# A change to a kernel

A Trainium2 kernel in raw Bass. Each change is traced through the code before it is run; then its result is given, and at the end why.

## The inputs

From the reference program:

~~~python
D_MODEL = 1024
BATCH = 1
SEQ = 512
DEPTH = 1
DEC_BATCH = 1
DEC_SEQ = 64
PAST_LEN = 512
CHUNK = 64
Q_BLOCK = 128
EPS = 1e-6
SSM_HEADS = 16
SSM_HEAD_DIM = 64
SSM_INNER = SSM_HEADS * SSM_HEAD_DIM
SSM_GROUPS = 2
SSM_STATE = 128
CONV_W = 4
CONV_DIM = SSM_INNER + 2 * SSM_GROUPS * SSM_STATE
SB_HEADS = 8
SB_HEAD_DIM = 64
SB_INNER = SB_HEADS * SB_HEAD_DIM
MEM_LEN = 256
MEM_HEADS = 4
MEM_HEAD_DIM = D_MODEL // MEM_HEADS
MOE_GROUPS = 4
EXPERTS_PER_GROUP = 4
N_EXPERTS = MOE_GROUPS * EXPERTS_PER_GROUP
TOP_K_INNER = 2
D_FF_EXPERT = 512
IN_SIZES = (SSM_INNER, CONV_DIM, SSM_HEADS, SB_INNER, SB_INNER, SB_INNER, D_MODEL, D_MODEL)
IN_COLS = sum(IN_SIZES)
kernel_name = "hybrid_ssd_stickbreak_hmoe_stream_step"
~~~

The reference program's inputs, by name, type and shape:

~~~text
x_prompt: float32 [1, 512, 1024]
x_sample: float32 [1, 64, 1024]
cache_sb_k: float32 [1, 1, 512, 8, 64]
cache_sb_v: float32 [1, 1, 512, 8, 64]
state_ssm: float32 [1, 1, 16, 64, 128]
state_conv: float32 [1, 1, 3, 1536]
cache_mem_k: float32 [1, 1, 256, 4, 256]
cache_mem_v: float32 [1, 1, 256, 4, 256]
mem_prompt: float32 [1, 256, 1024]
norm_mix: float32 [1, 1024]
w_in: float32 [1, 1024, 6160]
conv_w: float32 [1, 4, 1536]
conv_b: float32 [1, 1536]
dt_bias: float32 [1, 16]
a_log: float32 [1, 16]
d_skip: float32 [1, 16]
ssm_norm: float32 [1, 1024]
w_ssm_br: float32 [1, 1024, 1024]
w_sb_br: float32 [1, 512, 1024]
w_out: float32 [1, 1024, 1024]
norm_mem_q: float32 [1, 1024]
norm_mem_kv: float32 [1, 1024]
w_mem_q: float32 [1, 1024, 1024]
w_mem_kv: float32 [1, 1024, 2048]
w_mem_o: float32 [1, 1024, 1024]
norm_ffn: float32 [1, 1024]
w_group_router: float32 [1, 1024, 4]
w_expert_router: float32 [1, 1024, 16]
w_gate_e: float32 [1, 16, 1024, 512]
w_up_e: float32 [1, 16, 1024, 512]
w_down_e: float32 [1, 16, 512, 1024]
norm_final: float32 [1024]
~~~

## The kernel

This version passes the check below. Parts that the changes do not touch are left out, as marked.

~~~python
from contextlib import ExitStack
import numpy as np
import concourse.bass as bass
from concourse import mybir
F32 = mybir.dt.float32
F32R = mybir.dt.float32r
U32 = mybir.dt.uint32
BF16 = mybir.dt.bfloat16
ACT = mybir.ActivationFunctionType
ALU = mybir.AluOpType
AX = mybir.AxisListType
P = 128
D = 1024
KD = D // P
LP, LS = 512, 64
T = LP + LS
CH = [(0, 128), (128, 128), (256, 128), (384, 128), (512, 64)]
NC_ = len(CH)
# ... lines 19 to 22 left out
NE, FF, TOPG, EPG = 16, 512, 4, 4
CONV_C = 12
EPS = 1e-6
TS = NC_ * P
CAP = NC_ * P
BIG = 1.0e30
# ... lines 29 to 35 stand in the diff
        self.nc, self.words, self.at, self.count = nc, words, 0, 0
        self.base = -(-nc.sbuf_base // 32) * 32
        self.offset, self.twin = {}, {}
    def mark(self):
        return self.at
    def back(self, at):
        self.at = at
    def flat(self, n, dtype=F32):
        n += -n % 8
        self.count += 1
        t = self.nc.alloc_sbuf_tensor_at(f"buf{self.count}", [P, n * (1 if dtype is F32 else 2)], dtype,
                                         offset=self.base + 4 * self.at)
        self.offset[t.name] = (self.base + 4 * self.at, n)
        self.at += n
        assert self.at <= self.words, (self.at, self.words)
        return t
    def view(self, *shape):
        return shaped(self.flat(int(np.prod(shape))), shape)
    def half(self, *shape):
        return shaped(self.flat((int(np.prod(shape)) + 1) // 2, BF16), shape)
# ... lines 56 to 64 left out
        return bass.AP(tensor=self.twin[name], offset=ap.offset, ap=ap.ap)
# ... lines 66 to 72 left out
def bc(ap, shape):
    return ap.to_broadcast(list(shape))
def encoder_step(nc, I, O):
    ctx = ExitStack()
    with ctx:
        sem_names = []
        def sem(name):
            assert name not in sem_names
            sem_names.append(name)
            return ctx.enter_context(nc.semaphore(name))
        WORDS = 53200
        A = Arena(nc, WORDS)
        r32 = A.rounded
        ps = ctx.enter_context(nc.psum_tensor("ps", [P, 8 * 512], F32))
        bank = lambda b, n=1: ps[:, b * 512:(b + n) * 512]
# ... lines 88 to 93 left out
        X = A.view(NC_, D)
# ... lines 95 to 97 left out
        HT, HT_F, HT_END = A.guarded(KD, T)
        IDENT = A.view(P)
# ... lines 100 to 103 left out
        VT = A.view(100)
# ... lines 105 to 107 left out
        RI = A.view(24)
# ... lines 109 to 111 left out
        G_MIX, G_MKV, G_SSM, G_MQ, G_FFN = (VT[:, 8 * i:8 * i + 8] for i in range(5))
# ... lines 113 to 115 left out
        ring = A.mark()
        RAW = [A.view(WT) for _ in range(NRAW)]
        HI = [A.view(WT) for _ in range(NHI)]
        A.back(ring)
        MSLOT = [A.view(WT) for _ in range(6)]
# ... lines 121 to 130 stand in the diff
        spot = A.mark()
        A.back(base)
        HI_MO = [A.view(WT)]
        A.back(spot - KD * ML)
        HI_MO.append(A.view(WT))
        YSBT = A.view(4, T)
        mix = A.mark()
        VEC = A.view(P)
        CTXR = A.view(P)
        KR = A.view(NC_, 512)
# ... lines 141 to 148 left out
        PKR = A.view(4, 512)
# ... lines 150 to 204 left out
        MKV = A.view(2, 2 * D)
        MC = A.view(2, 2, D)
        late = A.mark()
        KM = A.view(2, KD, ML)
        MTH = A.view(KD, ML)
        A.back(late + 2 * KD * ML)
        PX = [A.view(ML) for _ in range(2)]
        PT = [A.view(2, T) for _ in range(2)]
        NM = A.view(20)
        RS = A.view(20)
        RR = A.view(20)
# ... lines 216 to 224 stand in the diff
        ECAP = A.view(NE)
        W4 = A.view(4)
        TW = A.half(NC_, NE, 5)
        LG = A.view(NC_, 20)
        MX, SM, PSEL, MA, MB, EX, DEN, GA, GB_, RF = (A.view(NC_) for _ in range(10))
        E4, EQ, OHG, LSEL, OH1, L2, OH2 = (A.view(NC_, 4) for _ in range(7))
        TSTR_B, ONES_B = A.half(P), A.half(P)
        MK = A.half(NC_, NE)
        assert A.at <= late
        A.back(late)
        A.view(NC_, D)
        YO = [A.view(D) for _ in range(2)]
# ... lines 237 to 243 stand in the diff
        CNT = A.view(NE)
        TMP, TMP2, DW, POSP, POSM = (A.view(NC_, NE) for _ in range(5))
        R1F, R2F = A.view(NC_), A.view(NC_)
        R12 = A.view(2, NC_)
# ... lines 248 to 252 left out
        TWO = A.half(NC_, 5)
# ... lines 254 to 256 left out
        assert A.at <= late + NC_ * D
# ... lines 258 to 263 left out
        ah_ready, al_ready = sem("ah_ready"), sem("al_ready")
# ... lines 265 to 267 left out
        late_stored = sem("late_stored")
# ... lines 269 to 273 left out
        ss_ready, rl_ready, ri_ready, xn_ready, tp_psum, ht_ready = (
            sem(n) for n in ("ss_ready", "rl_ready", "ri_ready", "xn_ready", "tp_psum", "ht_ready"))
        N_A, N_G, N_I, N_F = 0, 7, 12, 17
# ... lines 277 to 306 left out
        for n, (parts, _) in enumerate(tiles):
# ... lines 308 to 323 left out
        def split_low(dve, n):
            dve.wait_ge(wh_ready, n + 1)
            raw = tile_view(RAW[n % NRAW], n)
            nc.vector.tensor_tensor(r32(raw), raw, w_hi(n), ALU.subtract).then_inc(wl_ready, 1)
        A_HT, A_YSB, A_ZS, A_MG, A_MT, A_HT2, A_OT = 0, 5, 6, 14, 22, 23, 28
        def act_high(hi, src):
            nc.scalar.copy(r32(hi), src).then_inc(ah_ready, 1)
        def act_low(dve, count, src, hi):
            dve.wait_ge(ah_ready, count)
            nc.vector.tensor_tensor(r32(src), src, r32(hi), ALU.subtract).then_inc(al_ready, 1)
# ... lines 334 to 352 left out
        mkv_psum, mkv_rows, km_psum, km_ready = (sem(n) for n in ("mkv_psum", "mkv_rows", "km_psum", "km_ready"))
# ... lines 354 to 357 left out
        mo_psum, x2_ready = sem("mo_psum"), sem("x2_ready")
        retire = {}
        for first, count, psum, groups in ((W_K, 4, kv_psum, NC_), (W_Q, 2, q_psum, 2), (W_X, 6, xb_psum, 2),
                                           (W_Z, 4, zt_psum, 2), (W_DT, 1, dt_psum, 1), (W_O, 4, wo_psum, NC_),
                                           (W_KV, 8, mkv_psum, 2), (W_MQ, 4, q_psum, 2), (W_MO, 4, mo_psum, NC_)):
            for j in range(count):
                retire[first + j] = (psum, groups * (j + 1) + (Q_MEM if first == W_MQ else 0))
        for c in range(KD):
            retire[W_M + 2 * c] = (gb_psum, c + 1)
            retire[W_M + 2 * c + 1] = (sb_psum, c + 1)
        conv_step = sem("conv_step")
# ... lines 369 to 375 stand in the diff
        (gt_psum, gt_ready, ew_used, sg_ready, he_ready, het_psum, het_ready, yo_ready) = (
            sem(n) for n in ("gt_psum", "gt_ready", "ew_used", "sg_ready", "he_ready", "het_psum", "het_ready",
                             "yo_ready"))
        fin_loaded = [sem(f"fin_loaded{i}") for i in range(2)]
# ... lines 380 to 389 left out
        def out_dma(eng, dst, src, done=out_stored):
            eng.dma_start(dst, src).then_inc(done, 16)
            if done is out_stored:
                stored[0] += 1
        def norm_stat(i, src, n, scratch):
            sl = slice(i, i + 1)
            nc.scalar.activation(scratch[:n, :], src, ACT.Square, accum_out=SS[:n, sl]).then_inc(ss_ready, 1)
            nc.scalar.wait_ge(ss_ready, i + 1)
            nc.scalar.activation(RL[:n, sl], SS[:n, sl], ACT.Ln, scale=1.0 / D, bias=CST[:n, 0:1]).then_inc(rl_ready, 1)
            nc.scalar.wait_ge(rl_ready, i + 1)
            nc.scalar.activation(RI[:n, sl], RL[:n, sl], ACT.Exp, scale=-0.5).then_inc(ri_ready, 1)
        def norm_scale(dve, i, src, n, dst, reused):
            dve.wait_ge(ri_ready, i + 1)
            if reused:
                dve.wait_ge(tp_psum, i - 1)
            nc.vector.tensor_scalar(dst, src, RI[:n, i:i + 1], None, ALU.mult).then_inc(xn_ready, 1)
        def norm_banks(i, b0):
            return bank(b0 + 2 * (i % 2), 2).rearrange("p (c n) -> p c n", c=KD)
        def norm_turn(pe, i, src, n, b0):
            pe.wait_ge(xn_ready, i + 1)
            if i >= 2:
                pe.wait_ge(ht_ready, i - 1)
            for c in range(KD):
                last = nc.tensor.transpose(norm_banks(i, b0)[:, c, 0:n], src[:, c * P:(c + 1) * P], IDENT[:n, :n])
            last.then_inc(tp_psum, 1)
        def norm_gain(dve, i, gain, n, b0, dst):
            dve.wait_ge(tp_psum, i + 1)
            nc.vector.tensor_tensor(dst, norm_banks(i, b0)[:, :, 0:n], bc(gain.unsqueeze(2), [P, KD, n]),
                                    ALU.mult).then_inc(ht_ready, 1)
# ... lines 419 to 437 left out
        def one_hot(dve, e, buf):
            nc.vector.tensor_tensor(buf, bc(IOTA.unsqueeze(1), [P, NC_, P]),
                                    bc(POSB[:, :, e:e + 1], [P, NC_, P]), ALU.is_equal).then_inc(g_ready, 1)
        def row_index(dve, e0, e1):
            slots = bank(7)[:, 5 * e0:5 * e1].rearrange("p (e n) -> p e n", n=5)
            go(dve, nc.vector.tensor_copy(TMP2[:, 0, e0:e1], slots[:, :, 0]))
            nc.vector.scalar_tensor_tensor(out=IDX.bitcast(U32)[:, e0:e1], in0=TMP2[:, 0, e0:e1], scalar=float(P),
                                           in1=slots[:, :, 1], op0=ALU.mult, op1=ALU.add).then_inc(idx_ready, 1)
        def route_dve(dve):
# ... lines 447 to 453 left out
            dve.wait_ge(route_const, 4)
# ... lines 455 to 477 left out
            dve.wait_ge(tp_psum, N_I + NC_)
# ... lines 479 to 484 left out
            dve.wait_ge(g_psum, 1)
# ... lines 486 to 488 left out
            dve.wait_ge(g_psum, 2)
            row_index(dve, 1, 3)
        def gate_columns(dve):
# ... lines 492 to 503 left out
            b16 = lambda a: bc(a.unsqueeze(2), [P, NC_, NE])
            go(dve, v.tensor_tensor(DW, S1, b16(GA), ALU.mult))
            go(dve, v.tensor_tensor(TMP, S2, b16(GB_), ALU.mult))
            go(dve, v.tensor_tensor(DW, DW, TMP, ALU.add))
            go(dve, v.tensor_copy(TW[:, :, :, 2], DW))
            go(dve, v.tensor_tensor(DW, DW, TW[:, :, :, 2], ALU.subtract))
            go(dve, v.tensor_copy(TW[:, :, :, 3], DW))
            go(dve, v.tensor_tensor(TW[:, :, :, 4], DW, TW[:, :, :, 3], ALU.subtract))
            route_steps["gates"] = route_count[0]
        def gates_out(dve, e0, e1):
            v = nc.vector
            slots = bank(7)[:, 5 * e0:5 * e1].rearrange("p (e n) -> p e n", n=5)
            go(dve, v.tensor_copy(GATE[:, e0:e1], slots[:, :, 2]))
            go(dve, v.tensor_tensor(GATE2[:, e0:e1], GATE[:, e0:e1], slots[:, :, 3], ALU.add))
# ... lines 518 to 526 stand in the diff
            gates_out(dve, *GROUPS[g])
        def rows_step(dve):
            v = nc.vector
            go(dve, v.tensor_copy(POSP, bank(7)[:, 128:208].rearrange("p (c e) -> p c e", c=NC_)))
# ... lines 531 to 535 left out
            go(dve, v.scalar_tensor_tensor(out=POSP, in0=TMP2, scalar=float((NE - 1) * P), in1=POSP, op0=ALU.mult, op1=ALU.add))
            go(dve, v.tensor_tensor(POSP, POSP, bc(ECAP.unsqueeze(1), [P, NC_, NE]), ALU.add))
            for s_, r, i in ((S1, R1F, 0), (S2, R2F, 1)):
                go(dve, v.tensor_tensor(TMP, POSP, s_, ALU.mult))
                go(dve, v.tensor_reduce(r, TMP, AX.X, ALU.add))
                go(dve, v.tensor_copy(R12[:, i, :].bitcast(U32), r))
            go(dve, v.tensor_reduce(FLAG[:, 0:1], CNT, AX.X, ALU.max))
            v.tensor_copy(FLAG[:, 1:2].bitcast(U32), FLAG[:, 0:1]).then_inc(idx_ready, 1)
        def router_scores(pe, m):
            t0, n = CH[m]
# ... lines 546 to 549 left out
            pe.wait_ge(ht_ready, N_I + m + 1)
# ... lines 551 to 554 left out
        def slot_rows(pe, e, buf, c0, c1):
            for c in range(NC_):
                last = nc.tensor.matmul(bank(7)[:, 5 * e + c0:5 * e + c1], buf[0:CH[c][1], c, :],
                                        TW[0:CH[c][1], c, e, c0:c1], start=(c == 0), stop=(c == NC_ - 1))
            return last
        def route_pe(pe):
# ... lines 561 to 569 left out
            slot_rows(pe, 0, GM[0], 0, 2).then_inc(g_psum, 1)
            pe.wait_ge(g_ready, 3)
            slot_rows(pe, 1, GM[1], 0, 2)
            slot_rows(pe, 2, GM[2], 0, 2).then_inc(g_psum, 1)
            pe.wait_ge(idx_ready, 2)
        def route_gates(pe):
            pe.wait_ge(route, route_steps["gates"])
# ... lines 577 to 592 stand in the diff
                E_TILES.append(w[:, h * nk:(h + 1) * nk, :])
        expert_tiles("w_gate_e", 0)
        for e in range(NE):
            expert_tiles("w_up_e", e)
            if e + 1 < NE:
                expert_tiles("w_gate_e", e + 1)
            expert_tiles("w_down_e", e)
        NT = len(E_TILES)
        def used(name, e):
            return first_half[name, e] + 2
        def e_view(buf, t):
            return buf.rearrange("p (k f) -> p k f", k=E_TILES[t].shape[1])
        def e_raw(t):
            return e_view(MSLOT[t % NMRAW], t)
# ... lines 607 to 610 left out
        def expert_high(act, t):
            if t >= NT:
                return
            if t >= NMHI:
                act.wait_ge(ew_used, t - NMHI + 1)
            act.wait_ge(mring_loaded[t % NMRAW], 16 * (t // NMRAW + 1))
            nc.scalar.copy(e_hi(t), e_raw(t)).then_inc(wh_ready, 1)
        def expert_low(dve, t):
            if t >= NT:
                return
            dve.wait_ge(wh_ready, len(tiles) + t + 1)
            nc.vector.tensor_tensor(e_lo(t), e_raw(t), e_hi(t), ALU.subtract).then_inc(wl_ready, 1)
        A_E = A_OT + KD
        def a_tokens(e):
            return A_E + (1 if e == 0 else 2 * e)
# ... lines 626 to 631 stand in the diff
            sp.wait_ge(mo_psum, 4 * NC_)
# ... lines 633 to 654 stand in the diff
                for c in range(4):
                    last = nc.tensor.matmul(bank(5 + h), het[:, c, :], w[:, c, 512 * h:512 * (h + 1)],
                                            start=(c == 0), stop=(c == 3))
            return last
        def half_rows(pe, t, b, gth, gtl, h):
            pe.wait_ge(wl_ready, len(tiles) + t + 1)
            for i in range(4):
                k = 4 * h + i
                for j, (a, w) in enumerate(((gth, e_hi(t)), (gth, e_lo(t)), (gtl, e_hi(t)))):
                    last = nc.tensor.matmul(bank(b), r32(a[:, k, :]), w[:, i, :], start=(k == 0 and j == 0),
                                            stop=(k == KD - 1 and j == 2))
            last.then_inc(ew_used, 1)
        def half_down(pe, t, heth, hetl, h):
            pe.wait_ge(wl_ready, len(tiles) + t + 1)
            for c in range(2):
                for i in range(2):
                    k = 2 * h + i
                    for j, (a, w) in enumerate(((heth, e_hi(t)), (heth, e_lo(t)), (hetl, e_hi(t)))):
                        last = nc.tensor.matmul(bank(5 + c), r32(a[:, k, :]), w[:, i, 512 * c:512 * (c + 1)],
                                                start=(k == 0 and j == 0), stop=(k == 3 and j == 2))
            last.then_inc(ew_used, 1)
        def experts_pe(pe):
# ... lines 677 to 706 stand in the diff
                for h in range(2):
                    half_down(pe, first_half["w_down_e", e] + h, HETH[e % 2], HET[e % 2], h)
                if e < len(GROUPS):
                    route_group(pe, e)
        def experts_act(act):
            def silu(e):
                act.wait_ge(ew_used, used("w_gate_e", e))
                if e:
# ... lines 715 to 771 stand in the diff
                dve.wait_ge(sg_ready, e + 1)
                dve.wait_ge(ew_used, used("w_up_e", e))
# ... lines 774 to 781 stand in the diff
                if e == 0:
                    dve.wait_ge(g_psum, 3)
# ... lines 784 to 796 stand in the diff
                    pool.wait_ge(idx_ready, e + 1)
                for g, (e0, _) in enumerate(GROUPS):
                    if e == e0:
                        pool.wait_ge(idx_ready, 4 + 2 * g)
                if e >= NXG:
                    pool.wait_ge(gt_psum, e - NXG + 1)
                pool.indirect_dma_start(XG[e % NXG], None, hn_rows,
# ... lines 804 to 810 stand in the diff
                    for j in range(1, NC_):
                        body(e, j)
                        eng.wait_ge(y_stored[0], 16 * (NE // 2) + nth(e, j, 16))
        def nth(e, j, k=1):
            return e * (k * (NC_ - 1)) + k * j
        def oview(i):
            return OSLOT[i].rearrange("p (k f) -> p k f", f=FF if i < 2 else D)
        def ew(e, j, i):
            return NT + nth(e, j, 3) - 2 + i
# ... lines 820 to 829 stand in the diff
            pe = nc.tensor
            pe.wait_ge(g_ready, NE + nth(e, j, 3))
            for c in range(NC_):
                n = CH[c][1]
                last = pe.matmul(bank(7)[:, 0:5], GM[0][0:n, c, :], TWO[0:n, c, :], start=(c == 0), stop=(c == NC_ - 1))
# ... lines 835 to 841 stand in the diff
            pe.wait_ge(he_ready, NE + nth(e, j))
            turn_hidden(HE).then_inc(het_psum, 1)
            pe.wait_ge(het_ready, nth(e, j))
            expert_down(HET[0], oview(2)).then_inc(ew_used, 1)
        def overflow_dve(e, j):
            dve = nc.vector
            dve.tensor_scalar(PC.unsqueeze(2), POSM[:, :, bass.ds(e, 1)], -float(P * j), None, ALU.add).then_inc(g_ready, 1)
            dve.tensor_copy(TWO.unsqueeze(2), TW[:, :, bass.ds(e, 1), :]).then_inc(g_ready, 1)
# ... lines 850 to 865 stand in the diff
            dve.wait_ge(het_psum, NE + nth(e, j))
            dve.tensor_copy(HET[0], bank(4).rearrange("p (c n) -> p c n", c=4)).then_inc(het_ready, 1)
        def overflow_act(e, j):
            act = nc.scalar
# ... lines 870 to 883 stand in the diff
                    overflow_sp(e)
        def moe_pool(pool):
            pool.wait_ge(mo_psum, 1)
            pool.iota(IOTA, [[1, P]], base=0, channel_multiplier=0, allow_small_or_imprecise_dtypes=True).then_inc(route_const, 1)
            pool.iota(ECAP, [[P, NE]], base=0, channel_multiplier=0, allow_small_or_imprecise_dtypes=True).then_inc(route_const, 1)
            for i in range(4):
                last = pool.memset(W4[:, i:i + 1], float(8 >> i))
            last.then_inc(route_const, 1)
            for c in range(NC_):
                pool.memset(TW[:, c, :, 0], float(c))
            pool.iota(TW[:, :, :, 1], [[0, NC_], [0, NE]], base=0, channel_multiplier=1,
# ... lines 895 to 901 stand in the diff
                    for j in range(1, NC_):
                        overflow_pool(e, j)
                        pool.wait_ge(y_stored[0], 16 * (NE // 2) + nth(e, j, 16))
            for i in range(2):
                pool.wait_ge(y_stored[i], 16 * (NE // 2))
# ... lines 907 to 910 left out
            for m, (t0, n) in enumerate(CH):
                pool.wait_ge(fin_ready, m + 1)
                dst = O["y_prompt"][0, t0:t0 + n, :] if m < 4 else O["y_sample"][0]
                out_dma(pool, dst, X[:n, m, :], late_stored)
        def gather_results(pool, rows):
            for m, (t0, n) in enumerate(CH):
                if m >= 2:
                    pool.wait_ge(x3_ready, m - 1)
                for i in range(2):
                    pool.indirect_dma_start(XG[2 * (m % 2) + i][:n, :], None, rows,
# ... lines 921 to 931 stand in the diff
            overflow(act, overflow_act)
            exp_and_ln()
            for m, (_, n) in enumerate(CH):
                act.wait_ge(x3_ready, m + 1)
                norm_stat(N_F + m, X[:n, m, :], n, SQ2)
        def moe_dve(dve):
# ... lines 938 to 944 stand in the diff
                nc.vector.scalar_tensor_tensor(out=X[:n, m, :], in0=X[:n, m, :], scalar=RI[:n, 17 + m:18 + m], in1=NF[:n, :],
                                               op0=ALU.mult, op1=ALU.mult).then_inc(fin_ready, 1)
            for m, (_, n) in enumerate(CH):
                dve.wait_ge(fin_loaded[m % 2], 32 * (m // 2 + 1))
                nc.vector.tensor_tensor(X[:n, m, :], X[:n, m, :], XG[2 * (m % 2)][:n, :], ALU.add).then_inc(y1_sum, 1)
                dve.wait_ge(y1_sum, m + 1)
                nc.vector.tensor_tensor(X[:n, m, :], X[:n, m, :], XG[2 * (m % 2) + 1][:n, :], ALU.add).then_inc(x3_ready, 1)
# ... lines 952 to 961 left out
        def _(sp):
            xr = I["x_prompt"][0].rearrange("(m p) d -> p m d", p=P)
            def load_rows(dst):
                for m in range(4):
                    sp.dma_start(dst[:, m, :], xr[:, m, :]).then_inc(x_loaded[m], 16)
                sp.dma_start(dst[:LS, 4, :], I["x_sample"][0]).then_inc(x_loaded[4], 16)
            def load(n):
                if n >= NRAW:
                    sp.wait_ge(*retire[n - NRAW])
                for k0, src in tiles[n][0]:
                    sp.dma_start(tile_view(RAW[n % NRAW], n)[:, k0:k0 + src.shape[1], :], src).then_inc(ring_loaded[n % NRAW], 16)
# ... lines 973 to 975 left out
            for m in range(2):
                sp.dma_start(MR[:, m, :], I["mem_prompt"][0, m * P:(m + 1) * P, :]).then_inc(mem_loaded[m], 16)
            load(2)
            load(3)
            sp.dma_start(PVR, I["cache_sb_v"][0, 0].rearrange("(c p) h d -> p c (h d)", p=P)).then_inc(past_loaded, 16)
            sp.wait_ge(xn_ready, 7)
            sp.dma_start(PKR, I["cache_sb_k"][0, 0].rearrange("(c p) h d -> p c (h d)", p=P)).then_inc(past_loaded, 16)
            for n in range(4, W_X + 4):
                load(n)
            sp.wait_ge(ysb_ready, 5)
            sp.wait_ge(out_stored, 16 * KV_STORES)
# ... lines 987 to 990 left out
            sp.wait_ge(gb_psum, KD)
# ... lines 992 to 994 left out
            sp.wait_ge(mg_ready, KD)
            sp.wait_ge(wo_psum, 4 * NC_)
            sp.dma_start(MC[:, 0], I["cache_mem_k"][0, 0].rearrange("(m p) h d -> p m (h d)", p=P)).then_inc(memc_loaded, 16)
            sp.dma_start(MC[:, 1], I["cache_mem_v"][0, 0].rearrange("(m p) h d -> p m (h d)", p=P)).then_inc(memc_loaded, 16)
# ... lines 999 to 1001 left out
            sp.wait_ge(out_stored, 16 * MIX_STORES)
            sp.wait_ge(late_stored, 16 * (4 + NC_))
        @block.gpsimd
        def _(pool):
            rows = [("norm_mix", 0), ("norm_mem_kv", 8), ("ssm_norm", 16), ("norm_mem_q", 24), ("norm_ffn", 32),
# ... lines 1007 to 1010 left out
            pool.dma_start(VEC[52:100, :], I["conv_w"][0].rearrange("j (c p) -> (j c) p", p=P)).then_inc(vec_loaded, 16)
            pool.dma_start(CTXR[0:36, :], I["state_conv"][0, 0].rearrange("j (c p) -> (j c) p", p=P)).then_inc(vec_loaded, 16)
            for i, name in enumerate(("dt_bias", "a_log", "d_skip")):
                pool.dma_start(HCOL[0:NH, i:i + 1], I[name].rearrange("a h -> h a")).then_inc(vec_loaded, 16)
            pool.dma_start(WR[:, :, 0:4], I["w_group_router"][0].rearrange("(k p) n -> p k n", p=P)).then_inc(wr_loaded, 16)
            pool.dma_start(WR[:, :, 4:20], I["w_expert_router"][0].rearrange("(k p) n -> p k n", p=P)).then_inc(wr_loaded, 16)
# ... lines 1017 to 1058 left out
            for v in range(10):
# ... lines 1060 to 1065 left out
                nc.gpsimd.tensor_tensor(DX, XC[:, 4 * g:4 * g + 4, c * P:(c + 1) * P],
                                        bc(DP[:, 4 * g:4 * g + 4].unsqueeze(2), [P, 4, P]),
                                        ALU.mult).then_inc(dx_ready, 1)
# ... lines 1069 to 1071 left out
            for t in range(4):
                pool.wait_ge(mkv_rows, 4 * (t + 1))
                name = ("mem_k_prompt", "mem_v_prompt")[t // 2]
                dst = O[name][0, 0].rearrange("(m p) h d -> p m (h d)", p=P)[:, :, 512 * (t % 2):512 * (t % 2) + 512]
# ... lines 1076 to 1083 left out
        def act_ht(i):
            t0, n = CH[i]
            nc.scalar.wait_ge(ht_ready, i + 1)
# ... lines 1087 to 1090 left out
        def _(act):
# ... lines 1092 to 1208 left out
            for t in range(8):
# ... lines 1210 to 1217 left out
                if 2 <= t < NC_ + 2:
                    t0, n = CH[t - 2]
# ... lines 1220 to 1244 left out
        def _(dve):
# ... lines 1246 to 1253 left out
            for i in range(len(srcA) + 1):
                if i == 3:
                    split_low(dve, 0)
                if i < len(srcA):
                    src, n = srcA[i]
# ... lines 1259 to 1261 left out
                if i >= 3:
                    t0, n = CH[i - 3]
# ... lines 1264 to 1302 left out
            nc.vector.tensor_copy(SELP[0:NH], bc(IDENT[0:NH, 0:NH].unsqueeze(2), [NH, NH, HD])).then_inc(vec_ready, 1)
            for i in range(CONV_C):
# ... lines 1305 to 1308 left out
                nc.vector.tensor_copy(xr[:, 515:518].unsqueeze(2), ctxv).then_inc(conv_step, 1)
# ... lines 1310 to 1313 left out
                nc.vector.tensor_scalar(cv[:, 0:579], xr[:, 0:579], CW[:, 0, i:i + 1], CB[:, i:i + 1],
                                        ALU.mult, ALU.add).then_inc(conv_step, 1)
# ... lines 1316 to 1341 left out
            nc.vector.tensor_scalar(DTA[0:NH, :], DTT[0:NH, :], HCOL[0:NH, 3:4], -1.0, ALU.mult, ALU.mult).then_inc(dve_dt, 1)
            dve.wait_ge(dve_dt, 5)
            nc.vector.tensor_tensor_scan(CUM[0:NH, :], RST[0:NH, :], DTA[0:NH, :], 0.0, ALU.mult, ALU.add).then_inc(dve_dt, 1)
            dve.wait_ge(dve_dt, 6)
            last_cum = CUM[0:NH, :].rearrange("p (c t) -> p c t", t=P)[:, :, P - 1:P]
            nc.vector.tensor_tensor(DIAG[0:NH], bc(IDENT[0:NH, 0:NH].unsqueeze(1), [NH, NC_, NH]),
                                    bc(last_cum, [NH, NC_, NH]), ALU.mult).then_inc(dve_dt, 1)
# ... lines 1349 to 1356 left out
            nc.vector.tensor_tensor(TE, p7(160), CR, ALU.subtract).then_inc(pre_dve, 1)
            dve.wait_ge(pre_act, 2)
            nc.vector.tensor_tensor(WRW, DR, TE, ALU.mult).then_inc(pre_dve, 1)
# ... lines 1360 to 1383 left out
            for v in range(10):
# ... lines 1385 to 1391 left out
                nc.vector.tensor_tensor(SEG[v % 2], SEG[v % 2], bc(CBM[v % 2].unsqueeze(1), [P, 8, P]),
                                        ALU.mult).then_inc(m_ready, 1)
# ... lines 1394 to 1397 left out
                nc.vector.tensor_tensor(T1[v % 2].rearrange("p j t -> p (j t)"), bank(4), ECS,
                                        ALU.mult).then_inc(t1_done, 1)
                hs = HS[:, sq, g, :].rearrange("p (h q) -> p h q", h=8)
                nc.vector.tensor_tensor(hs, hs, bc(CD[:, c, 8 * g:8 * g + 8].unsqueeze(2), [P, 8, HD]),
                                        ALU.mult).then_inc(h_dec, 1)
# ... lines 1403 to 1421 left out
                nc.vector.tensor_tensor(zv, zv, t1[:, :, 0:n], ALU.mult).then_inc(yz_done, 1)
# ... lines 1423 to 1431 left out
            for i in range(KD):
                nc.vector.scalar_tensor_tensor(out=ZS[:, i, :], in0=ZS[:, i, :], scalar=G_SSM[:, i:i + 1], in1=RB,
                                               op0=ALU.mult, op1=ALU.mult).then_inc(yn_ready, 1)
# ... lines 1435 to 1437 left out
            for c in range(KD):
# ... lines 1439 to 1441 left out
                nc.vector.tensor_tensor(halves(M1[c % 2]), pair(4), halves(GS[c % 2]), ALU.mult).then_inc(m1_done, 1)
                dve.wait_ge(sb_psum, c + 1)
                dve.wait_ge(gb_ready, c + 1)
                nc.vector.tensor_tensor(halves(MG[:, c, :]), pair(6), halves(GB[c % 2]), ALU.mult).then_inc(m2_done, 1)
# ... lines 1446 to 1465 left out
            for t in range(8):
# ... lines 1467 to 1470 left out
                if 1 <= t < NC_ + 1:
                    t0, n = CH[t - 1]
                    norm_gain(dve, N_G + t - 1, G_MQ, n, 4, HT[:, :, t0:t0 + n])
                if 2 <= t < NC_ + 2:
                    t0, n = CH[t - 2]
# ... lines 1476 to 1484 left out
            def pt_out(a):
                h, m = divmod(a, 5)
                t0, n = CH[m]
# ... lines 1488 to 1498 left out
            for a in range(20):
# ... lines 1500 to 1503 left out
                nc.vector.tensor_reduce(NM[:n, a:a + 1], bank(a % 2)[:n, 0:ML], AX.X, ALU.max, negate=True).then_inc(nm_ready, 1)
# ... lines 1505 to 1509 left out
                nc.vector.tensor_scalar(PX[a % 2][:n, :], PX[a % 2][:n, :], RR[:n, a:a + 1], None, ALU.mult).then_inc(pn_ready, 1)
            pt_out(19)
            out_low(MH - 1)
            split_low(dve, W_MO + 2)
            split_low(dve, W_MO + 3)
# ... lines 1515 to 1524 stand in the diff
                    xv = X[:n, m, 256 * t:256 * (t + 1)]
                    nc.vector.tensor_tensor(xv, xv, bank((4 * m + t) % 3)[:n, 0:256], ALU.add).then_inc(x2_ready, 1)
                    if m and t == 0:
                        ffn_scale(m - 1)
# ... lines 1529 to 1552 left out
        def _(pe):
# ... lines 1554 to 1556 left out
            nc.tensor.transpose(bank(7)[:, 128:164], CTXR[0:36, :], IDENT[0:36, 0:36]).then_inc(vec_psum, 1)
# ... lines 1558 to 1560 left out
            for i in range(20):
# ... lines 1562 to 1564 left out
                if t == 0:
                    pe.wait_ge(al_ready, A_HT + (m + 1 if m < 4 else 5))
# ... lines 1567 to 1569 left out
            for i in range(4):
                if i % 2 == 0:
                    pe.wait_ge(wl_ready, W_Q + i // 2 + 1)
                if i < 2:
                    pe.wait_ge(ht_ready, 7)
                else:
                    pe.wait_ge(q_ready, i - 1)
                tproj(2 * (i % 2), W_Q + i // 2, (i % 2) * P, HTH, HT).then_inc(q_psum, 1)
            pe.wait_ge(kv_rows, 20)
            pe.wait_ge(past_loaded, 32)
            for b in range(9):
                if b >= 4:
                    pe.wait_ge(kt_ready, b - 3)
                rows = KR[:, b, :] if b < 4 else PKR[:, b - 4, :] if b < 8 else KR[:, 4, :]
# ... lines 1584 to 1650 left out
            for i in range(CONV_C):
# ... lines 1652 to 1658 left out
                tproj(2 * (i % 2), W_X + i // 2, (i % 2) * P, HTH, HT).then_inc(xb_psum, 1)
            for i in range(KD):
# ... lines 1661 to 1666 left out
                tproj(2 * (i % 2), W_Z + i // 2, (i % 2) * P, HTH, HT).then_inc(zt_psum, 1)
# ... lines 1668 to 1674 left out
            for s in range(2):
                nc.tensor.transpose(bank(6)[0:36, P * s:P * (s + 1)], TAIL[:, s].rearrange("p j c -> p (j c)"),
                                    IDENT).then_inc(dp_psum, 1)
            pe.wait_ge(wl_ready, W_DT + 1)
            pe.wait_ge(zt_ready, 7)
            tproj(0, W_DT, 0, HTH, HT).then_inc(dt_psum, 1)
# ... lines 1681 to 1802 left out
            for b in range(4):
# ... lines 1804 to 1806 left out
                src = MKV[:, m, 0:D] if s == 0 else MC[:, 0, m, :]
# ... lines 1808 to 1820 left out
            def mscores(a):
                h, m = divmod(a, 5)
                t0, n = CH[m]
# ... lines 1824 to 1897 left out
~~~

## The check

Each version is built for the chip and then run in the instruction-level simulator with its race detector on. The run must end, and the outputs must be finite and agree with the reference within bounds. A version can fail by a data race, a semaphore race, a deadlock, NaN or inf, wrong values, a read of memory that it has not written, or a refusal by the build. The simulator fills memory that was never written with NaN and refuses most reads of bytes that still belong to an earlier tile. The race detector takes semaphore waits and drains, with what follows from them, as order. Queue order serves between TensorE's matmuls and transposes, except in the row-tile case below; on another engine it does not order a compute instruction's write after an earlier compute instruction's read, whatever the distance. It also counts as data races, when nothing orders them, two engines on one PSUM bank and 32-partition quadrant, reads included; two matmuls from different row tiles of one tiling mode into one bank and quadrant; and two Pool instructions in which different Q7 cores both read or both write the same 16 partitions, the cores being counted from each operand's start partition. A wait on an engine's compute instruction covers its earlier compute instructions. Most reads of SBUF or PSUM bytes last written under another tensor's name are refused, padding included.

## Change 1, to the kernel above

~~~diff
--- before.py
+++ after.py
@@ -29,7 +29,7 @@
 C_Z, C_X, C_DT, C_Q, C_K, C_V, C_GS, C_GB = 0, 1024, 2560, 2576, 3088, 3600, 4112, 5136
 NRAW, NHI = 4, 2
 WT = 2048
-NMRAW, NMHI = 8, 4
+NMRAW, NMHI = 8, 6
 NXG = 4
 class Arena:
     def __init__(self, nc, words):
@@ -121,10 +121,6 @@
         A.back(ring)
         OSLOT = [A.view(2 * WT) for _ in range(3)]
         base = A.mark()
-        A.back(NC_ * D)
-        GM_B = [A.half(NC_, P) for _ in range(3)]
-        assert A.at <= NC_ * D + KD * T
-        A.back(base)
         XN = [A.view(D) for _ in range(2)]
         SQ = A.view(D)
         MT = A.view(KD, ML)
@@ -216,9 +212,14 @@
         A.back(late)
         XNR = A.view(NC_, D)
         A.back(base)
-        MSLOT += [A.view(WT) for _ in range(NMRAW + NMHI - 6)]
+        MSLOT += [A.view(WT) for _ in range(6)]
+        spot = A.mark()
+        A.back(NC_ * D)
+        MSLOT += [A.view(WT) for _ in range(2)]
+        A.back(spot)
         XG = [A.view(D) for _ in range(NXG)]
         GT = [A.view(KD, P) for _ in range(2)]
+        GF = GT[0].rearrange("p k n -> p (k n)")
         GTH = [A.view(KD, P) for _ in range(2)]
         HET = [A.view(4, P) for _ in range(2)]
         IOTA = A.half(P)
@@ -237,7 +238,7 @@
         S1, S2 = A.view(NC_, NE), A.view(NC_, NE)
         A.back(late)
         NF = A.view(D)
-        GM = [A.half(NC_, P) for _ in range(3)] + GM_B
+        GM = [A.half(NC_, P) for _ in range(3)]
         POSB = A.half(NC_, NE)
         SG, HE = A.view(FF), A.view(FF)
         HETH = [A.view(4, P) for _ in range(2)]
@@ -369,7 +370,7 @@
         wr_loaded, hn_stored = sem("wr_loaded"), sem("hn_stored")
         lg_psum, route, route_exp, pos_psum, g_ready, g_psum = (
             sem(n) for n in ("lg_psum", "route", "route_exp", "pos_psum", "g_ready", "g_psum"))
-        route_const, idx_ready, nf_loaded = sem("route_const"), sem("idx_ready"), sem("nf_loaded")
+        route_const, idx_ready, gains_loaded = sem("route_const"), sem("idx_ready"), sem("gains_loaded")
         mring_loaded = [sem(f"mring_loaded{i}") for i in range(NMRAW)]
         xg_loaded = [sem(f"xg_loaded{i}") for i in range(NXG)]
         y_stored = [sem(f"y_stored{i}") for i in range(2)]
@@ -518,9 +519,7 @@
             v.tensor_tensor(GATE[:, e0:e1], GATE2[:, e0:e1], slots[:, :, 4], ALU.add).then_inc(idx_ready, 1)
         def group_one_hots(dve, g):
             for e in range(*GROUPS[g]):
-                if e >= 6:
-                    dve.wait_ge(g_psum, 3 + (e - 6) // 3)
-                one_hot(dve, e, GM[e % 6])
+                one_hot(dve, e, GM[e % 3])
         def group_out(dve, g):
             dve.wait_ge(g_psum, 4 + g)
             row_index(dve, *GROUPS[g])
@@ -577,16 +576,16 @@
             for e in range(3):
                 last = slot_rows(pe, e, GM[e], 2, 5)
             last.then_inc(g_psum, 1)
-        GROUPS = ((3, 6), (6, 9), (9, 12), (12, 16))
+        GROUPS = ((3, 6), (6, 9), (9, 12), (12, 14), (14, 16))
         def route_group(pe, g):
             for e in range(*GROUPS[g]):
                 pe.wait_ge(g_ready, e + 1)
-                last = slot_rows(pe, e, GM[e % 6], 0, 5)
+                last = slot_rows(pe, e, GM[e % 3], 0, 5)
             last.then_inc(g_psum, 1)
         E_TILES = []
         first_half = {}
         def expert_tiles(name, e):
-            w = I[name][0, e].rearrange("(k p) f -> p k f", p=P)
+            w = I[name][0, e].rearrange("(p k) f -> p k f", p=P)
             nk = w.shape[1] // 2
             first_half[name, e] = len(E_TILES)
             for h in range(2):
@@ -626,6 +625,9 @@
         def a_hidden(e):
             return A_E + (2 * e + 3 if e + 1 < NE else 2 * e + 2)
         def experts_sp(sp):
+            sp.wait_ge(mo_psum, 1)
+            sp.wait_ge(late_stored, 16 * 4)
+            sp.dma_start(GF, I["norm_ffn"].to_broadcast([P, D])).then_inc(gains_loaded, 16)
             for m, (t0, n) in enumerate(CH):
                 sp.wait_ge(xn_ready, N_I + m + 1)
                 sp.dma_start(hn_rows[t0:t0 + n, :], XNR[:n, m, :]).then_inc(hn_stored, 16)
@@ -633,22 +635,25 @@
             for t in range(NT):
                 if t == 6:
                     sp.wait_ge(ht_ready, N_I + NC_)
+                    sp.wait_ge(xg_loaded[0], 16)
                 if t >= NMRAW:
                     sp.wait_ge(ew_used, t - NMRAW + 1)
                 sp.dma_start(e_raw(t), E_TILES[t]).then_inc(mring_loaded[t % NMRAW], 16)
                 if t == 20:
-                    sp.dma_start(NF, I["norm_final"].rearrange("(a d) -> a d", a=1).to_broadcast([P, D])).then_inc(nf_loaded, 16)
+                    sp.dma_start(NF, I["norm_final"].rearrange("(a d) -> a d", a=1).to_broadcast([P, D])).then_inc(gains_loaded, 16)
         def turn_tokens(src):
+            rows = src.rearrange("t (p k) -> t k p", k=KD)
             for c in range(KD):
-                last = nc.tensor.transpose(bank(0, 2)[:, c * P:(c + 1) * P], src[:, c * P:(c + 1) * P], IDENT)
+                last = nc.tensor.transpose(bank(0, 2)[:, c * P:(c + 1) * P], rows[:, c, :], IDENT)
             return last
         def expert_rows(b, gt, w):
             for k in range(KD):
                 last = nc.tensor.matmul(bank(b), gt[:, k, :], w[:, k, :], start=(k == 0), stop=(k == KD - 1))
             return last
         def turn_hidden(he):
+            rows = he.rearrange("t (p k) -> t k p", k=4)
             for c in range(4):
-                last = nc.tensor.transpose(bank(4)[:, c * P:(c + 1) * P], he[:, c * P:(c + 1) * P], IDENT)
+                last = nc.tensor.transpose(bank(4)[:, c * P:(c + 1) * P], rows[:, c, :], IDENT)
             return last
         def expert_down(het, w):
             for h in range(2):
@@ -677,30 +682,33 @@
             def turn(e):
                 pe.wait_ge(xg_loaded[e % NXG], 16 * (e // NXG + 1))
                 if e:
-                    pe.wait_ge(gt_ready, e)
+                    pe.wait_ge(al_ready, a_tokens(e - 1))
                 turn_tokens(XG[e % NXG]).then_inc(gt_psum, 1)
-            def rows(name, e, b):
-                for h in range(2):
-                    half_rows(pe, first_half[name, e] + h, b, GTH[e % 2], GT[e % 2], h)
+            def rows(name, e, b, h):
+                half_rows(pe, first_half[name, e] + h, b, GTH[e % 2], GT[e % 2], h)
             turn(0)
             pe.wait_ge(al_ready, a_tokens(0))
-            rows("w_gate_e", 0, 2)
+            rows("w_gate_e", 0, 2, 0)
+            rows("w_gate_e", 0, 2, 1)
             for e in range(NE):
                 if e + 1 < NE:
                     turn(e + 1)
                 if e:
                     pe.wait_ge(he_ready, e)
-                rows("w_up_e", e, 3)
+                rows("w_up_e", e, 3, 0)
+                rows("w_up_e", e, 3, 1)
                 if e + 1 < NE:
                     pe.wait_ge(al_ready, a_tokens(e + 1))
                     pe.wait_ge(sg_ready, e + 1)
-                    rows("w_gate_e", e + 1, 2)
+                    rows("w_gate_e", e + 1, 2, 0)
                 if e == 0:
                     route_gates(pe)
                 pe.wait_ge(he_ready, e + 1)
                 if e:
                     pe.wait_ge(al_ready, a_hidden(e - 1))
                 turn_hidden(HE).then_inc(het_psum, 1)
+                if e + 1 < NE:
+                    rows("w_gate_e", e + 1, 2, 1)
                 pe.wait_ge(al_ready, a_hidden(e))
                 if e:
                     pe.wait_ge(yo_ready, e)
@@ -715,57 +723,54 @@
                     act.wait_ge(he_ready, e)
                 nc.scalar.activation(SG, bank(2), ACT.Silu).then_inc(sg_ready, 1)
             def tokens_high(e):
-                act.wait_ge(gt_ready, e + 1)
-                act_high(GTH[e % 2], GT[e % 2])
+                act.wait_ge(gt_psum, e + 1)
+                if e >= 2:
+                    act.wait_ge(ew_used, used("w_up_e", e - 2))
+                act_high(GTH[e % 2], bank(0, 2).rearrange("p (c n) -> p c n", c=KD))
             tokens_high(0)
-            expert_high(act, 4)
             silu(0)
-            expert_high(act, 5)
             for e in range(NE):
                 if e + 1 < NE:
                     tokens_high(e + 1)
                 t = 6 + 6 * e
-                for i in range(3):
+                for i in range(2):
                     expert_high(act, t + i)
+                act.wait_ge(het_psum, e + 1)
+                if e >= 2:
+                    act.wait_ge(ew_used, used("w_down_e", e - 2))
+                act_high(HETH[e % 2], bank(4).rearrange("p (c n) -> p c n", c=4))
+                expert_high(act, t + 2)
                 if e + 1 < NE:
                     silu(e + 1)
-                act.wait_ge(het_psum, e + 1)
-                act_high(HETH[e % 2], bank(4).rearrange("p (c n) -> p c n", c=4))
-                for i in range(3, 5):
+                for i in range(3, 6):
                     expert_high(act, t + i)
                 act.wait_ge(ew_used, used("w_down_e", e))
+                if e >= 2:
+                    act.wait_ge(y_stored[e % 2], 16 * (e // 2))
                 if e == 0:
                     act.wait_ge(idx_ready, 3)
                 for g, (e0, _) in enumerate(GROUPS):
                     if e == e0:
                         act.wait_ge(idx_ready, 5 + 2 * g)
-                if e >= 2:
-                    act.wait_ge(y_stored[e % 2], 16 * (e // 2))
                 nc.scalar.activation(YO[e % 2], bank(5, 2), ACT.Copy, scale=GATE[:, e:e + 1]).then_inc(yo_ready, 1)
                 act.wait_ge(yo_ready, e + 1)
                 act.dma_start(y_rows[e * P:(e + 1) * P, :], YO[e % 2]).then_inc(y_stored[e % 2], 16)
-                expert_high(act, t + 5)
         def experts_dve(dve):
-            def tokens(e):
-                dve.wait_ge(gt_psum, e + 1)
-                if e >= 2:
-                    dve.wait_ge(ew_used, used("w_up_e", e - 2))
-                gain_tokens(GT[e % 2]).then_inc(gt_ready, 1)
-            expert_low(dve, 0)
-            expert_low(dve, 1)
-            tokens(0)
-            act_low(dve, a_tokens(0), GT[0], GTH[0])
-            expert_low(dve, 2)
+            def tokens_low(e):
+                dve.wait_ge(ah_ready, a_tokens(e))
+                nc.vector.tensor_tensor(r32(GT[e % 2]), bank(0, 2).rearrange("p (c n) -> p c n", c=KD), r32(GTH[e % 2]),
+                                        ALU.subtract).then_inc(al_ready, 1)
+            for t in range(3):
+                expert_low(dve, t)
+            tokens_low(0)
             expert_low(dve, 3)
             gate_columns(dve)
             expert_low(dve, 4)
             for e in range(NE):
                 t = 6 + 6 * e
                 if e + 1 < NE:
-                    tokens(e + 1)
+                    tokens_low(e + 1)
                 expert_low(dve, t - 1)
-                if e + 1 < NE:
-                    act_low(dve, a_tokens(e + 1), GT[(e + 1) % 2], GTH[(e + 1) % 2])
                 expert_low(dve, t)
                 if 1 <= e <= len(GROUPS):
                     group_out(dve, e - 1)
@@ -774,8 +779,6 @@
                 if e:
                     dve.wait_ge(het_psum, e)
                 nc.vector.tensor_tensor(HE, bank(3), SG, ALU.mult).then_inc(he_ready, 1)
-                expert_low(dve, t + 1)
-                expert_low(dve, t + 2)
                 dve.wait_ge(ah_ready, a_hidden(e))
                 nc.vector.tensor_tensor(r32(HET[e % 2]), bank(4).rearrange("p (c n) -> p c n", c=4), r32(HETH[e % 2]),
                                         ALU.subtract).then_inc(al_ready, 1)
@@ -784,13 +787,10 @@
                     gates_out(dve, 0, 3)
                 if e < len(GROUPS):
                     group_one_hots(dve, e)
-                expert_low(dve, t + 3)
-                expert_low(dve, t + 4)
-                if e == 5:
+                for i in range(1, 5):
+                    expert_low(dve, t + i)
+                if e == len(GROUPS) + 1:
                     rows_step(dve)
-        def gain_tokens(dst):
-            return nc.vector.tensor_tensor(dst, bank(0, 2).rearrange("p (c n) -> p c n", c=KD),
-                                           bc(G_FFN.unsqueeze(2), [P, KD, P]), ALU.mult)
         def experts_pool(pool):
             for e in range(NE):
                 if e < 2:
@@ -804,7 +804,7 @@
                                         bass.IndirectOffsetOnAxis(ap=IDX.bitcast(U32)[:, e:e + 1], axis=0)
                                         ).then_inc(xg_loaded[e % NXG], 16)
         def overflow(eng, body):
-            eng.wait_ge(idx_ready, 12)
+            eng.wait_ge(idx_ready, 14)
             count = eng.value_load(FLAG[0:1, 1:2].bitcast(U32), min_val=0, max_val=T)
             with eng.If(count > P):
                 with eng.Fori(0, NE) as e:
@@ -820,10 +820,10 @@
         def overflow_sp(e):
             nc.sync.wait_ge(y_stored[0], 16 * (NE // 2) + nth(e, 0, 16))
             for i, name in enumerate(("w_gate_e", "w_up_e", "w_down_e")):
-                nc.sync.dma_start(oview(i), I[name][0, bass.ds(e, 1)].rearrange("a (k p) f -> p (a k) f", p=P)
+                nc.sync.dma_start(oview(i), I[name][0, bass.ds(e, 1)].rearrange("a (p k) f -> p (a k) f", p=P)
                                   ).then_inc(mring_loaded[0], 16)
         def overflow_pool(e, j):
-            nc.gpsimd.wait_ge(idx_ready, 12 + nth(e, j, 4))
+            nc.gpsimd.wait_ge(idx_ready, 14 + nth(e, j, 4))
             nc.gpsimd.indirect_dma_start(XG[0], None, hn_rows, bass.IndirectOffsetOnAxis(ap=IDXO.bitcast(U32), axis=0)
                                          ).then_inc(xg_loaded[0], 16)
         def overflow_pe(e, j):
@@ -835,7 +835,7 @@
             last.then_inc(g_psum, 1)
             pe.wait_ge(xg_loaded[0], 16 * (NE // NXG) + nth(e, j, 16))
             turn_tokens(XG[0]).then_inc(gt_psum, 1)
-            pe.wait_ge(gt_ready, NE + nth(e, j))
+            pe.wait_ge(gt_ready, nth(e, j))
             pe.wait_ge(mring_loaded[0], 16 * (-(-NT // NMRAW)) + e * 48 + 48)
             expert_rows(2, GT[0], oview(0)).then_inc(ew_used, 1)
             expert_rows(3, GT[0], oview(1)).then_inc(ew_used, 1)
@@ -850,16 +850,16 @@
             dve.wait_ge(g_ready, NE + nth(e, j, 3) - 1)
             dve.tensor_tensor(GM[0], bc(IOTA.unsqueeze(1), [P, NC_, P]), bc(PC.unsqueeze(2), [P, NC_, P]),
                               ALU.is_equal).then_inc(g_ready, 1)
-            dve.wait_ge(g_psum, 7 + nth(e, j))
+            dve.wait_ge(g_psum, 8 + nth(e, j))
             dve.tensor_copy(SLOTO, bank(7)[:, 0:5]).then_inc(idx_ready, 1)
-            dve.wait_ge(idx_ready, 9 + nth(e, j, 4))
+            dve.wait_ge(idx_ready, 11 + nth(e, j, 4))
             dve.tensor_tensor(GATEO[:, 0:1], SLOTO[:, 2:3], SLOTO[:, 3:4], ALU.add).then_inc(idx_ready, 1)
-            dve.wait_ge(idx_ready, 10 + nth(e, j, 4))
+            dve.wait_ge(idx_ready, 12 + nth(e, j, 4))
             dve.tensor_tensor(GATEO[:, 1:2], GATEO[:, 0:1], SLOTO[:, 4:5], ALU.add).then_inc(idx_ready, 1)
             dve.scalar_tensor_tensor(out=IDXO.bitcast(U32), in0=SLOTO[:, 0:1], scalar=float(P), in1=SLOTO[:, 1:2],
                                      op0=ALU.mult, op1=ALU.add).then_inc(idx_ready, 1)
             dve.wait_ge(gt_psum, NE + nth(e, j))
-            gain_tokens(GT[0]).then_inc(gt_ready, 1)
+            dve.tensor_copy(GT[0], bank(0, 2).rearrange("p (c n) -> p c n", c=KD)).then_inc(gt_ready, 1)
             dve.wait_ge(sg_ready, NE + nth(e, j))
             dve.wait_ge(ew_used, ew(e, j, 1))
             dve.tensor_tensor(HE, bank(3), SG, ALU.mult).then_inc(he_ready, 1)
@@ -870,14 +870,14 @@
             act.wait_ge(ew_used, ew(e, j, 0))
             act.activation(SG, bank(2), ACT.Silu).then_inc(sg_ready, 1)
             act.wait_ge(ew_used, ew(e, j, 2))
-            act.wait_ge(idx_ready, 12 + nth(e, j, 4))
+            act.wait_ge(idx_ready, 14 + nth(e, j, 4))
             act.activation(YO[0], bank(5, 2), ACT.Copy, scale=GATEO[:, 1:2]).then_inc(yo_ready, 1)
             act.wait_ge(yo_ready, NE + nth(e, j))
             act.dma_start(y_rows[bass.ds(e * P + NE * P * j, P), :], YO[0]).then_inc(y_stored[0], 16)
         def moe_sp(sp):
             experts_sp(sp)
             sp.wait_ge(ew_used, NT)
-            sp.wait_ge(idx_ready, 12)
+            sp.wait_ge(idx_ready, 14)
             count = sp.value_load(FLAG[0:1, 1:2].bitcast(U32), min_val=0, max_val=T)
             with sp.If(count > P):
                 with sp.Fori(0, NE) as e:
@@ -895,7 +895,7 @@
                       allow_small_or_imprecise_dtypes=True).then_inc(route_const, 1)
             experts_pool(pool)
             pool.wait_ge(gt_psum, NE)
-            pool.wait_ge(idx_ready, 12)
+            pool.wait_ge(idx_ready, 14)
             count = pool.value_load(FLAG[0:1, 1:2].bitcast(U32), min_val=0, max_val=T)
             with pool.If(count > P):
                 for e in range(NE):
@@ -921,11 +921,13 @@
                                             bass.IndirectOffsetOnAxis(ap=R12.bitcast(U32)[:n, i, m:m + 1], axis=0)
                                             ).then_inc(fin_loaded[m % 2], 16)
         def moe_act(act):
-            for t in range(NMHI):
+            for t in range(4):
                 expert_high(act, t)
             act.wait_ge(route, route_exps)
             nc.scalar.activation(E4, E4, ACT.Exp).then_inc(route_exp, 1)
             nc.scalar.activation(EX, EX, ACT.Exp).then_inc(route_exp, 1)
+            for t in range(4, NMHI):
+                expert_high(act, t)
             act.wait_ge(idx_ready, 2)
             experts_act(act)
             act.wait_ge(y_stored[0], 16 * (NE // 2))
@@ -938,7 +940,7 @@
             route_dve(dve)
             experts_dve(dve)
             overflow(dve, overflow_dve)
-            dve.wait_ge(nf_loaded, 16)
+            dve.wait_ge(gains_loaded, 32)
             def finish(m):
                 n = CH[m][1]
                 dve.wait_ge(ri_ready, N_F + m + 1)
@@ -1515,10 +1517,15 @@
             router_prepare(dve)
             def ffn_scale(m):
                 n = CH[m][1]
-                norm_scale(dve, N_I + m, X[:n, m, :], n, XNR[:n, m, :], False)
+                dve.wait_ge(ri_ready, N_I + m + 1)
+                if m == 0:
+                    dve.wait_ge(gains_loaded, 16)
+                nc.vector.scalar_tensor_tensor(out=XNR[:n, m, :], in0=X[:n, m, :], scalar=RI[:n, N_I + m:N_I + m + 1],
+                                               in1=GF[:n, :], op0=ALU.mult, op1=ALU.mult).then_inc(xn_ready, 1)
             def ffn_gain(m):
                 t0, n = CH[m]
-                norm_gain(dve, N_I + m, G_FFN, n, 4, HT[:, :, t0:t0 + n])
+                dve.wait_ge(tp_psum, N_I + m + 1)
+                nc.vector.tensor_copy(HT[:, :, t0:t0 + n], norm_banks(N_I + m, 4)[:, :, 0:n]).then_inc(ht_ready, 1)
             for m, (_, n) in enumerate(CH):
                 for t in range(4):
                     dve.wait_ge(mo_psum, 4 * m + t + 1)
~~~

### Trace

1. Hunks in order.
 - NMHI 4→6.
 - GM_B removed.
 - MSLOT becomes 6+6+2 views, the last two at word NC_*D; GF aliases GT[0].
 - GM has 3 buffers.
 - nf_loaded becomes gains_loaded.
 - one_hot uses e % 3; GROUPS has five entries.
 - Expert weights become "(p k)", with matching strides in turn_tokens and turn_hidden.
 - experts_sp loads GF and adds an xg_loaded[0] wait.
 - experts_pe splits the gate halves around turn_hidden.
 - ACT takes token highs from PSUM; DVE takes token lows from PSUM.
 - gain_tokens goes; ffn_scale multiplies by GF.
 - rows_step moves to e == 6; idx_ready, g_psum and gt_ready constants change.

2. Slots. 6+6+2 = 14 = NMRAW+NMHI. Slots 0..11 keep their addresses, so XG, GT and later views do not move. GM's first three buffers keep their place after NF, so POSB does not move either. Slots 12 and 13 take words 5120..9216, inside the bound 9728 of the removed assert. Lines 95 to 97, before `HT`, are left out. Is it HT or another activation buffer still in use? The definition of e_hi is left out too; in the order implied by NMRAW+NMHI, tiles 4 and 5 are the first to use these slots. They are issued in moe_act after `act.wait_ge(route, route_exps)`. The exponentials follow the logits, which need all router matmuls on PE, and the projections that read activations precede those. Either owner is finished; closed by that wait.

3. GF. GT[0] is at base + 12288 + 4096 = base + 16384 words. That is below late, near MKV/MC; lines 150 to 204 hide the exact owner. The DMA follows `sp.wait_ge(mo_psum, 1)`, which covers PE's attention reads, and `sp.wait_ge(late_stored, 16 * 4)`. The final wait 16*(4+NC_) and the four-trip MKV store loop suggest that late_stored counts those four stores, though the store line is left out. Could SP block itself? mo_psum needs the W_MO tiles, loaded earlier on SP in the left-out lines; late_stored needs only Pool's stores. No printed cycle appears.

4. Who writes GF before it is read? DVE waits gains_loaded 16 at m == 0. The second increment comes at t == 20, after SP has waited on all five xn_ready values, so it cannot satisfy that wait. The last wait of 32 needs both. GF is a view of GT[0], hence the same tensor name. Shape [1, D] to [P, D] agrees with depth 1. The scalar_tensor_tensor has X and GF starting at partition 0 and a [P,1] scalar, as the printed NF operation does.

5. Can tokens_low(0) overwrite GF too early? It waits on ah_ready, from an ACT copy that waited gt_psum, from a transpose that waited on gather 0, which needs the stored rows and hence xn_ready of every ffn_scale. Ordered. GT is then written through r32 and read through r32 in half_rows. The overflow branch writes and reads it plain.

6. Values. Gathered rows already carry the gain. HT is now a copy of transposed gained rows, so the router sees the same product. Tokens transpose as out[p] = x[8p+c], and weights use row 8p+k. Hidden uses 4p+c with weight row 4p+k. Half tiles take k 0..3 and 4..7, or 0..1 and 2..3, as half_rows and half_down index them. Overflow uses the same split.

7. New PSUM reads. act_high reads banks 0 and 1 after gt_psum; DVE then reads them with one PSUM input and one SBUF input, which is legal: the Trainium skill's PSUM page allows at most one tensor input from PSUM. Could PE refill the banks early? turn(e) waits `al_ready, a_tokens(e - 1)`, posted after the DVE read, itself after the ACT read. The counts are tokens 1, 2, 4, 6 and hidden 3, 5, 7 past A_E; DVE and ACT issue them in that order. Closed.

8. GTH reuse. tokens_high(E) waits `used("w_up_e", E - 2)`, the last matmul reading that pair; DVE's read is covered through al_ready. HETH waits on w_down of e−2. Closed.

9. Tile order and six high slots. Tiles: gate0 0,1; up0 2,3; gate1 4,5; down0 6,7; up1 8,9; gate2 10,11. ACT raises 0..3, 4, 5, then 6,7,8,9,10,11. DVE lowers 0,1,2,3,4, then 5,6, then 7..10. Both stay sequential, so the wh and wl counts hold. At e = 15, t = 96 = NT: tile 95 is lowered and later calls return. Slot reuse: tile 6 needs ew_used 1, tile 8 needs 3, tile 11 needs 6.

10. Deadlock at e = 0? PE does up0, gate1 first half (low 4 exists), route_gates (gate_columns precedes the loop), turn_hidden, gate1 second half (low 5 is at the loop top). ACT's het wait is met before it needs gate1 complete for silu(1). DVE's HET needs ACT's HETH, which precedes silu(1). down0 needs lows 6 and 7; low 7 follows HET and its high is already issued. A middle e = 5 has lows 34 (previous trip), 35 and 36 early, down tiles 36 and 37: the same pattern. At e = 15 no gate or next token remains, and PE skips both. The added `xg_loaded[0], 16` wait holds SP before tile 6 only; gather 0 needs the routing and no tile. Closed.

11. The gate accumulation in bank 2 now stays open across transposes. Those write bank 4, and route matmuls write bank 7. The PSUM page's `first_mm` clears only its own bank, so bank 2 keeps its bits. silu(e) has read bank 2 before gate(e+1) starts, by sg_ready e+1.

12. One-hots. Group 0 rewrites GM[0..2] after g_psum 3. Group 1 is rewritten after group_out(0) waited g_psum 4 in the same trip. The last group, experts 14 and 15 in GM[2] and GM[0], follows group_out(3) and g_psum 7. In `route_group`, bank 7 is rewritten by PE after g_ready from one-hots issued behind the DVE reads; the DVE increment covers those. The removed `g_psum, 3 + (e - 6) // 3` wait is thus replaced.

13. Counts. idx_ready: 2, then 3, then five groups of two give 13, rows_step gives 14. Pool waits 4+2g and ACT 5+2g; expert 14 needs 12 and 13, posted at DVE trip 5. g_psum ends at 8. First overflow trip: 15, 16, 17, 18 against waits 11+4, 12+4, 14+4, and g_psum 8+1. gt_ready now counts overflow alone. YO's reordered waits still precede its write, with idx_ready 3 posted at trip 0.

14. Forecast: no fault follows from the printed lines. The riskiest access is the GF DMA into GT[0] over late attention data, held by `mo_psum, 1` with `late_stored, 16 * 4`; next are slots 12 and 13, held by the route wait. The remaining doubt is the owners of those words. A pass is expected.

Verdict before the run: it passes the check (chance of passing: 82 in 100).

### Result

The version passed the check. It also gave the right result on a Trainium2 chip.

## Why change 1 passed

A near version failed with a data race:

~~~text
RaceCondition: Single-core race (core 0)
WRITE(buf133_181) without proper synchronization with prior op READ(buf109_157) that updates late_stored to 16, but this WRITE only waited on late_stored >= 0. Both are SDMA packets (numbered per (queue, engine) ring, over the whole run, in the order their producers registered them): prior is packets on SWDGE queue 0 (qPoolDynamic) engines 0,1,2,3,4,5,6,7,8,9,10,11,12,13,14,15 (#21 on engine 0); current is packets on HWDGE queue of SP (qSPDynamicHW) engines 0,1,2,3,4,5,6,7,8,9,10,11,12,13,14,15 (#86 on engine 0): different DMA queues, and nothing but a waited semaphore orders packets across qu [cut]
[cut]
~~~

From that version to this one:

~~~diff
--- before.py
+++ after.py
@@ -627,4 +627,5 @@
         def experts_sp(sp):
             sp.wait_ge(mo_psum, 1)
+            sp.wait_ge(late_stored, 16 * 4)
             sp.dma_start(GF, I["norm_ffn"].to_broadcast([P, D])).then_inc(gains_loaded, 16)
             for m, (t0, n) in enumerate(CH):
@@ -921,9 +922,11 @@
                                             ).then_inc(fin_loaded[m % 2], 16)
         def moe_act(act):
-            for t in range(NMHI):
+            for t in range(4):
                 expert_high(act, t)
             act.wait_ge(route, route_exps)
             nc.scalar.activation(E4, E4, ACT.Exp).then_inc(route_exp, 1)
             nc.scalar.activation(EX, EX, ACT.Exp).then_inc(route_exp, 1)
+            for t in range(4, NMHI):
+                expert_high(act, t)
             act.wait_ge(idx_ready, 2)
             experts_act(act)
~~~

The change loads `norm_ffn` by DMA into `GF`, which is `GT[0]` laid over words that earlier held attention data. Before it, the printed code first wrote `GT[0]` from DVE after the first token transpose, much later.

`sp.wait_ge(mo_psum, 1)` covers PE work, but not stores that Pool has queued and whose packets may still be reading. `sp.wait_ge(late_stored, 16 * 4)` covers those: four stores of 16 each.

The near version lacks that wait. Its message names a read on `qPoolDynamic` that brings `late_stored` to 16, and a write on SP's queue that had waited only for `late_stored >= 0`. Likely buf133 is `GT[0]` and the read is the first key or value store; neither name is printed.

The deciding rule is that issuing DMAs on different queues one after the other does not order them; a wait on the earlier one's completion semaphore, which the message and the Trainium skill's DMA page name, does.

The other differing lines hold `expert_high` for tiles 4 and 5 behind `act.wait_ge(route, route_exps)`, likely to protect the words at `NC_ * D`; the shown message does not concern them, and their fault alone is not run.

Elsewhere the gain moves into `XNR`, the strided transposes match "(p k)" weights, and ACT and DVE read banks 0 and 1 in turn.

The trace in hindsight. The forecast was right. Steps 3 and 14 decided it: they placed the main risk at the `GF` load and closed it with `late_stored`, the wait whose absence the near run reports.

Recounted: `GT[0]` at base + 16384; 14 slots; `idx_ready` 14; `g_psum` 8; tile 11 needs `ew_used` 6; expert 14 needs `idx_ready` 12 and 13.

Step 3 rested on left-out lines for the buffer's owner and for the stores that raise `late_stored`; the message confirms that such a store exists. Step 2 rested on left-out lines for the owner of words 5120 to 9216, for `e_hi` and for the value of `route_exps`; the pass settles that no race was found there, without naming the owner.

To carry over. When a change makes a DMA fill a buffer laid over older data, list the earlier DMA stores that still read those words and check for a wait on their full completion count; a wait on a compute engine's semaphore need not cover them.
